# A change to a kernel

A Trainium2 kernel in raw Bass. Each change is traced through the code before it is run; then its result is given, and at the end why.

## The inputs

From the reference program:

~~~python
D_MODEL = 1024
BATCH = 1
SEQ = 1024
DEPTH = 2
GRID_W = 64
CTX_LEN = 256
N_EVEN = (DEPTH + 1) // 2
N_ODD = DEPTH // 2
NORM_EPS = 1e-6
CONV_WIDTH = D_MODEL // 2
CONV_TAPS = 3
RWKV_HEAD = 64
RWKV_HEADS = (D_MODEL // 2) // RWKV_HEAD
RWKV_WIDTH = RWKV_HEADS * RWKV_HEAD
DECAY_LORA = 64
ICLR_LORA = 64
RWKV_GN_EPS = 64e-5
A_COLS = 4 * CONV_WIDTH
RWKV_SHIFT_COLS = 3 * RWKV_WIDTH + DECAY_LORA + ICLR_LORA
RWKV_SPLITS = (RWKV_WIDTH, 2 * RWKV_WIDTH, 3 * RWKV_WIDTH, 3 * RWKV_WIDTH + DECAY_LORA)
EV_PROJ = A_COLS + RWKV_SHIFT_COLS + RWKV_WIDTH
EV_MIX = CONV_WIDTH + RWKV_WIDTH
MLA_HEADS = 8
QK_NOPE = 128
QK_ROPE = 64
V_HEAD = 128
Q_LORA = 384
KV_LORA = 256
MLA_WIDTH = MLA_HEADS * V_HEAD
Z_OFF = Q_LORA + KV_LORA + QK_ROPE
OD_PROJ = Z_OFF + MLA_WIDTH
SM_SCALE = (QK_NOPE + QK_ROPE) ** -0.5
ROPE_THETA = 10000.0
ROPE_PAIRS = QK_ROPE // 4
Q_BLOCK = 128
_first_inputs = first_inputs
_narrow_inputs = first_inputs
DEPTH_2 = 1
MIX_WIDTH = D_MODEL
def setup_inputs(seed=0):
    out = dict(first_inputs(seed))
    for name, value in second_inputs(seed + 1).items():
        if name != "x":
            out[name + "_2"] = value
    return out
def setup_inputs(seed=0):
    import zlib
    import numpy as np
    out = dict(_drawn_inputs(seed))
    spreads = {}
    factors = {}
    for name, (base, spread) in spreads.items():
        noise = np.random.default_rng([zlib.crc32(name.encode()), seed]).standard_normal(out[name].shape)
        drawn = base * np.exp(spread * noise) if base else spread * noise
        out[name] = jnp.asarray(drawn.astype(out[name].dtype))
    for name, factor in factors.items():
        out[name] = (out[name] * factor).astype(out[name].dtype)
    return out
~~~

## The kernel

This version passes the check below. Parts that the changes do not touch are left out, as marked.

~~~python
from contextlib import ExitStack
import concourse.bass as bass
from concourse import mybir
import numpy as np
F32 = mybir.dt.float32
F32R = mybir.dt.float32r
ALU = mybir.AluOpType
ACT = mybir.ActivationFunctionType
AX = mybir.AxisListType.X
P = 128
BANK = 512
D = 1024
# ... lines 13 to 19 left out
CH = 64
# ... lines 21 to 105 left out
def phase_start(g, x, ring, late):
    nc = g.nc
    NP, NW = FIRST_PAIRS, 5
# ... lines 109 to 112 left out
    done, rowed, turned, placed, biased = (g.sem(f"ada_{x}") for x in ("done", "rows_copied", "turned", "placed", "biased"))
# ... lines 114 to 271 left out
def phase_even_inputs(g, h, x_rows, ring, late):
# ... lines 273 to 281 left out
    tables, done = (g.sem(f"ev_{x}") for x in ("tables", "done"))
# ... lines 283 to 297 left out
    with ExitStack() as ctx:
# ... lines 299 to 309 left out
        MIX = {"lora": lora, "k": mk, "r": mr, "v": mv}
        mu_no = lambda kind, i: {"lora": 12, "k": 4 + i, "r": i, "v": 8 + i}[kind]
        seg_of = [(0, 1), (CTX, CTX + 3), (CTX + BANK, CTX + 3 + BANK)]
        with nc.Block() as block:
# ... lines 314 to 352 left out
            def _(pe):
                def lora_products(p, d, c):
# ... lines 355 to 364 left out
                    for x, r in enumerate((slice(0, 64), slice(64, 128))):
# ... lines 366 to 435 left out
            def _(act):
# ... lines 437 to 468 left out
                def sigmoids(p, d, c):
# ... lines 470 to 473 left out
                    for x, (dst, bias) in enumerate(((sw, "w0"), (ic, "a0"))):
                        act.wait_ge(lora_mm, 6 * u + 2 * c + x + 1)
                        A(dst[:, o:o + n], aux[x][:, 0:n], ACT.Sigmoid, bias=col(g, bias, 4 * d + p)).then_inc(sig, 1)
# ... lines 477 to 565 left out
            def _(dve):
# ... lines 567 to 588 left out
                def shift(kind, i):
                    n = at[kind, i]
                    s, mu, dst = shift_no(n), mu_no(kind, i), MIX[kind]
# ... lines 592 to 596 left out
                    for o, q, m in SEG_PAD:
                        stt(out=dst[:, o:o + m], in0=tmp[:, q - 1:q - 1 + m], scalar=hmu[:, mu:mu + 1], in1=dst[:, o:o + m],
# ... lines 599 to 603 left out
                def decay(p, d):
                    u = 2 * p + d
                    flip = slice(None, None, -1) if d else slice(None)
# ... lines 607 to 693 left out
                    dve.wait_ge(ksum, p + 1)
                    stt(out=t1[:], in0=t1[:], scalar=col(g, "r_k", p), in1=mr[:], op0=ALU.mult, op1=ALU.mult).then_inc(rksum, 1)
                    n = at["gb", p]
                    dve.wait_ge(y, 3 * p + 3)
                    for b, (o, m) in enumerate(GROUPS):
                        q = seg_of[b][1]
                        dve.wait_ge(done, NG * n + b + 1)
                        tt(res[:, o:o + m], ps[:, n % 2, b, 0:m], tmp[:, q - 1:q - 1 + m], ALU.mult).then_inc(byb, 1)
                    dve.wait_ge(z_out, NG * (p + 1))
                    dve.wait_ge(byb, NG * (p + 1))
                    tt(res[:], res[:], tmp[:, 0:T], ALU.mult).then_inc(gated, 1)
                    for c, (o, m) in enumerate(CH3):
                        dve.wait_ge(bon_mm, 3 * p + c + 1)
                        tt(t1[:, o:o + m], aux[c % 2][:, 0:m], mv[:, o:o + m], ALU.mult).then_inc(bon_out, 1)
        close_ring(g, ring)
        g.live += [*late.loaded, late.even, late.odd]
LEVELS = (2, 4, 8, 16)
@phase
def phase_scan(g):
    nc = g.nc
    NL = len(LEVELS)
    NB = T // P
# ... lines 716 to 723 stand in the diff
    yst = {(d, b): g.sem(f"sc_stored{d}{b}") for d in range(2) for b in range(2)}
    levels_ready = g.sem("sc_level_masks")
    consts, zeroed = g.sem("sc_consts"), g.sem("sc_zeroed")
    def done(eng, x, d, n, r=None):
        k = reps.get(x, 1)
        eng.wait_ge(S[x, d], n * k + (k if r is None else r + 1))
    def first_token(d, n):
        if d == 0:
            return P * n
        return P * (NBC - 1 - n) if n < NBC else CTX + P * (NB - 1 - n)
    HEADS = [(p, h) for h in range(2) for p in range(4)]
    ORDER = [(0, 1), (1, 0)]
    half = lambda x: slice(64 * x, 64 * x + 64)
    with ExitStack() as ctx:
        def sb(name, shape):
            return ctx.enter_context(nc.sbuf_tensor(f"sc_{name}", shape, F32))
        ar, bk, vt = sb("ar", [P, 3, 2, 4, 2, P]), sb("bk", [P, 2, 2, 4, 2, 2, CH]), sb("vt", [P, 2, 2, 4, P])
        M, UV = sb("M", [P, 2, 2, 2, 8, 2, CH]), sb("UV", [P, 2, 2, 2, 8, CH])
        Bt, MV, Zf = sb("Bt", [P, 2, 2, 2, BANK]), sb("MV", [P, 2, 2, BANK]), sb("Zf", [P, 2, 2, 8, CH])
        dg, Z, X, P5 = (sb(x, [P, 2, 8, 32]) for x in ("diag", "Z", "X", "P5"))
        mD, Pm = sb("mD", [P, 2, 8, CH]), sb("Pm", [P, 2, 8, CH])
        Zs = sb("Z_swapped", [P, 2, 4, 32])
        W = sb("W", [P, 2, BANK])
        St, tmp, y = sb("S", [P, 2, 4, CH]), sb("Stmp", [P, 2, 4, CH]), sb("y", [P, 2, 2, 4, P])
        m1, mx = sb("m1", [P, 2, 2, CH]), sb("mx", [P, 2, 2, 32])
        lmh = sb("lm_halves", [P, 2, NL, CH])
        lm, hm, am, eye = sb("lm", [P, 2, NL, 32]), sb("hm", [P, CH]), sb("am", [P, 2]), sb("eye", [P, 32])
        bAB = [ctx.enter_context(nc.psum_tensor(f"sc_bAB{d}", [P, 2 * BANK], F32)) for d in range(2)]
        bA, bB = ([b[:, BANK * x:BANK * x + BANK] for b in bAB] for x in range(2))
        bC, bD = ([ctx.enter_context(nc.psum_tensor(f"sc_b{x}{d}", [P, BANK], F32)) for d in range(2)] for x in "CD")
        CROSSED = [(j, q, crossed) for jj in range(4) for q in range(2) for j, crossed in ((jj, False), (jj + 4, True))]
        level_out = lambda d: bAB[d][:].rearrange("s (j c) -> s j c", j=8)[:, :, 0:32]
        with nc.Block() as block:
            @block.sync
            def _(sp):
# ... lines 759 to 764 stand in the diff
                                     g.arT[d].rearrange("c p k t -> c (p k) t")[:, :, at:at + P]).then_inc(ld[d, n % 2], 16)
                        if n >= 2:
                            done(sp, "trBK", d, n - 2)
                        for q in range(2):
                            to = at + CH * q
                            for x in range(2):
                                sp.dma_start(bk[:, n % 2, d, :, q, x ^ q], g.bkT[d][:, :, x, to:to + CH]).then_inc(ld[d, n % 2], 16)
                            sp.dma_start(vt[:, n % 2, d, :, half(1 - q)], g.vT[:, :, to:to + CH]).then_inc(ld[d, n % 2], 16)
                def store(n):
                    for d in range(2):
                        at = first_token(d, n)
# ... lines 776 to 783 stand in the diff
                        store(n - 1)
                    if n + 2 < NB:
                        load(n + 2)
                for d in range(2):
                    for b in range(2):
                        sp.wait_ge(yst[d, b], 16 * (NB // 2))
            @block.tensor
            def _(pe):
                mm = nc.tensor.matmul
                def settle():
                    pe.nop(nofuse=True)
                def gram(n, q):
                    for d in range(2):
                        if q == 0:
                            pe.wait_ge(ld[d, n % 2], 112 * (n // 2 + 1))
                            if n:
                                done(pe, "Pev", d, n - 1)
                                done(pe, "zf", d, n - 1)
                        else:
                            done(pe, "mk0", d, n)
                        settle()
                        for p in range(4):
                            for h in range(2):
                                r, c = half(h), half(q)
                                last = mm((bA, bB)[h][d][:, 128 * p:128 * p + 128], bk[r, n % 2, d, p, q].rearrange("c x t -> c (x t)"),
                                          ar[r, n % 3, d, p, :, c], start=True, stop=True)
                        last.then_inc(S[("g0", "g1")[q], d], 2)
                def turn_v(n):
                    for d in range(2):
                        done(pe, "mk1", d, n, 0)
                        for p in range(4):
                            last = nc.tensor.transpose(bA[d][:, 128 * p:128 * p + 128], vt[:, n % 2, d, p], g.ident[:])
                        last.then_inc(S["trV", d], 1)
                def turn_bk(n, x):
                    for d in range(2):
                        if x == 0:
                            done(pe, "mk1", d, n, 1)
                        else:
                            done(pe, "Vev", d, n)
                        for p in range(4):
                            last = nc.tensor.transpose((bB, bA)[x][d][:, 128 * p:128 * p + 128],
                                                       bk[:, n % 2, d, p, x].rearrange("c x t -> c (x t)"), g.ident[:])
                        last.then_inc(S["trBK", d], 1)
                def mask_v(n):
                    for d in range(2):
                        done(pe, "Vev", d, n)
                        done(pe, "BKev", d, n, 0)
                        settle()
                        for j in range(8):
                            for q in range(2):
                                k = half(1 - q)
                                last = mm(bB[d][half(q), 64 * j:64 * j + 64], M[k, n % 2, d, q, j, 0], UV[k, n % 2, d, q, j],
                                          start=True, stop=True)
                        last.then_inc(S["MV", d], 1)
                def level_p(n, l):
                    for d in range(2):
                        done(pe, "X", d, n, l)
                        if l == 0:
                            done(pe, "BKev", d, n, 1)
                            done(pe, "MVev", d, n)
                            done(pe, "blocks", d, n)
                        settle()
                        for j, q, crossed in CROSSED:
                            c, o = half(q), half(1 - q if crossed else q)
                            last = mm(bAB[d][o, 128 * j:128 * j + 32], mD[c, d, j], X[c, d, j], start=True, stop=True)
                        last.then_inc(S["P", d], 1)
                def level_z(n, l):
                    for d in range(2):
                        done(pe, "Pm", d, n, l)
                        done(pe, "Zs", d, n, 2 * l + 1)
                        settle()
                        for j, q, crossed in CROSSED:
                            o, c = half(q), half(1 - q if crossed else q)
                            last = mm(bAB[d][o, 128 * j:128 * j + 32], Pm[c, d, j], Zs[c, d, j - 4] if crossed else Z[c, d, j],
                                      start=True, stop=True)
                        last.then_inc(S["Z", d], 1)
                def last_p(n):
                    for d in range(2):
                        done(pe, "X", d, n, NL)
                        settle()
                        a, o = (0, 1) if d == 0 else (1, 0)
                        for j in range(8):
                            for q in range(2):
                                ra, ro = 64 * q + 32 * a, 64 * q + 32 * o
                                last = mm(bA[d][ro:ro + 32, 32 * j:32 * j + 32], M[ra:ra + 32, n % 2, d, q, j, 0, 32 * o:32 * o + 32],
                                          X[ra:ra + 32, d, j], start=True, stop=True, tile_position=(ra, ro))
                        last.then_inc(S["lastP", d], 1)
                def last_z(n):
                    for d in range(2):
                        done(pe, "Pev", d, n)
                        settle()
                        a, o = (0, 1) if d == 0 else (1, 0)
                        for j in range(8):
                            for q in range(2):
                                ra, ro = 64 * q + 32 * a, 64 * q + 32 * o
                                last = mm(bB[d][ra:ra + 32, 32 * j:32 * j + 32], P5[ro:ro + 32, d, j], Z[ro:ro + 32, d, j],
                                          start=True, stop=True, tile_position=(ro, ra))
                        last.then_inc(S["lastZ", d], 1)
                def state_w(n, e):
                    if n or e:
                        m, f = (n, 0) if e else (n - 1, 1)
                        for d in range(2):
                            done(pe, "snew", d, m, f)
                            done(pe, "y1", d, m, f)
                            done(pe, "y", d, m, f)
                    else:
                        pe.wait_ge(zeroed, 1)
                    settle()
                    for p in range(4):
                        for h in range(2):
                            for d in range(2):
                                o, c = 256 * h + 64 * p, half(ORDER[d][e])
                                last = mm((bC, bD)[h][d][c, o:o + 64], ar[half(h), n % 3, d, p, 0, c], St[half(h), d, p], start=True, stop=True)
                                if p == 3 and h == 1:
                                    last.then_inc(S["W", d], 1)
                def state_u(n, e):
                    for d in range(2):
                        done(pe, "Wev", d, n, 2 * e + 1)
                        if e == 0:
                            done(pe, "zf", d, n)
                    settle()
                    for j in range(8):
                        for d in range(2):
                            o, c = slice(64 * j, 64 * j + 64), half(ORDER[d][e])
                            last = mm(bC[d][c, o], Zf[c, n % 2, d, j], W[c, d, o], start=True, stop=True)
                            if j == 7:
                                last.then_inc(S["U", d], 1)
                def state_sums(n, e):
                    b = n % 2
                    for d in range(2):
                        done(pe, "Uev", d, n, e)
                    settle()
                    for p in range(4):
                        for h in range(2):
                            for d in range(2):
                                q, r, j = ORDER[d][e], half(h), 4 * h + p
                                mm(bD[d][r, 256 + 64 * p:320 + 64 * p], Bt[:, b, d, q, half(2 * p + h)], UV[:, b, d, q, j], start=True, stop=True)
                        for h in range(2):
                            for d in range(2):
                                q, r, j = ORDER[d][e], half(h), 4 * h + p
                                mm(bD[d][r, 64 * p:64 * p + 64], UV[:, b, d, q, j], M[:, b, d, q, j, 1], start=True, stop=True)
                def state_read(n, e):
                    settle()
                    for p in range(4):
                        for h in range(2):
                            for d in range(2):
                                c, r = half(ORDER[d][e]), half(h)
# ... lines 931 to 975 stand in the diff
                    if new:
                        last_z(n)
            @block.gpsimd
            def _(pool):
                pool.wait_ge(consts, 96)
                for n in range(NB):
# ... lines 982 to 988 stand in the diff
                                                    ALU.mult).then_inc(S["blocks", d], 1)
            @block.vector
            def _(dve):
                tt, stt = nc.vector.tensor_tensor, nc.vector.scalar_tensor_tensor
                flat = lambda t: t.rearrange("s j c -> s (j c)")
                def masked(n, q, h):
                    for d in range(2):
                        done(dve, ("g0", "g1")[q], d, n, h)
                        tt(M[:, n % 2, d, q, 4 * h:4 * h + 4].rearrange("s j k t -> s j (k t)"),
                           (bA, bB)[h][d][:].rearrange("s (j c) -> s j c", j=4),
                           m1[:, d].rearrange("s k t -> s (k t)").unsqueeze(1).broadcast_to([P, 4, 2 * CH]),
# ... lines 1000 to 1006 stand in the diff
                        tt(Z[:, d], Z[:, d], eye[:].unsqueeze(1).broadcast_to([P, 8, 32]), ALU.add).then_inc(S["Zbase", d], 1)
                    for d in range(2):
                        done(dve, "Zbase", d, n)
                        nc.vector.transpose(flat(X[:, d]), flat(Z[:, d])).then_inc(S["X", d], 1)
                def level_mask(n, l):
                    for d in range(2):
                        done(dve, "P", d, n, l)
                        tt(Pm[:, d].rearrange("s j (a c) -> s j a c", a=2),
                           level_out(d).unsqueeze(2).broadcast_to([P, 8, 2, 32]),
                           lmh[:, d, l].rearrange("s (a c) -> s a c", a=2).unsqueeze(1).broadcast_to([P, 8, 2, 32]),
                           ALU.mult).then_inc(S["Pm", d], 1)
                def level_add(n, l):
                    for d in range(2):
                        done(dve, "Z", d, n, l)
                        tt(Z[:, d], Z[:, d], level_out(d), ALU.add).then_inc(S["Zadd", d], 1)
                        done(dve, "Zadd", d, n, l)
                        nc.vector.transpose(flat(X[:, d]), flat(Z[:, d])).then_inc(S["X", d], 1)
                def inverse_diagonal(n):
                    for d in range(2):
                        tt(Zf[:, n % 2, d].rearrange("s j (a c) -> s j a c", a=2), Z[:, d].unsqueeze(2).broadcast_to([P, 8, 2, 32]),
                           hm[:].rearrange("s (a c) -> s a c", a=2).unsqueeze(1).broadcast_to([P, 8, 2, 32]), ALU.mult).then_inc(S["zdiag", d], 1)
                def inverse_corner(n):
                    for d in range(2):
# ... lines 1030 to 1033 left out
                        stt(out=z, in0=bB[d][:, 0:256].rearrange("s (j c) -> s j c", j=8), scalar=am[:, d:d + 1], in1=z,
                            op0=ALU.mult, op1=ALU.add).then_inc(S["zf", d], 1)
                def state_w(n, e):
                    for d in range(2):
                        c = half(ORDER[d][e])
                        done(dve, "W", d, n, e)
                        if e == 0:
                            done(dve, "MVev", d, n)
                        for h in range(2):
                            o = slice(256 * h, 256 * h + 256)
                            tt(W[c, d, o], (bC, bD)[h][d][c, o], MV[c, n % 2, d, o], ALU.add).then_inc(S["Wev", d], 1)
                def state_s(n, e):
                    for d in range(2):
                        done(dve, "YS", d, n, e)
                        tt(tmp[:, d].rearrange("c p i -> c (p i)"), St[:, d].rearrange("c p i -> c (p i)"),
                           bD[d][:, 256:512], ALU.add).then_inc(S["stmp", d], 1)
                    for d in range(2):
                        pc = g.PC[:, d, first_token(d, n) // CH + ORDER[d][e]]
                        done(dve, "stmp", d, n, e)
                        tt(St[:, d], tmp[:, d], pc.unsqueeze(2).broadcast_to([P, 4, CH]), ALU.mult).then_inc(S["snew", d], 1)
                def output(n, e):
                    for d in range(2):
                        yq = y[:, n % 2, d, :, half(ORDER[d][e])]
                        done(dve, "y1", d, n, e)
                        tt(yq, bD[d][:, 0:256].rearrange("c (p t) -> c p t", p=4), yq, ALU.add).then_inc(S["y", d], 1)
                nc.vector.memset(St[:], 0.0).then_inc(zeroed, 1)
                dve.wait_ge(consts, 96)
                for d in range(2):
                    tt(lmh[:, d].rearrange("s l (a c) -> s l a c", a=2), lm[:, d].unsqueeze(2).broadcast_to([P, NL, 2, 32]),
                       hm[:].rearrange("s (a c) -> s a c", a=2).unsqueeze(1).broadcast_to([P, NL, 2, 32]), ALU.mult).then_inc(levels_ready, 1)
                dve.wait_ge(levels_ready, 2)
                for n in range(NB + 1):
                    new, old = n < NB, n >= 1
# ... lines 1067 to 1093 stand in the diff
                    if old:
                        state_s(n - 1, 1)
                    if new:
                        inverse_corner(n)
                    if old:
                        output(n - 1, 1)
# ... lines 1100 to 1114 stand in the diff
                        for q in range(2):
                            k = half(1 - q)
                            cp(UV[k, n % 2, d, q].rearrange("s (h p) c -> s h p c", h=2),
                               bA[d][k].rearrange("s (p h c) -> s h p c", p=4, h=2)).then_inc(S["Vev", d], 1)
                def turned_bk(n, x):
                    for d in range(2):
                        done(act, "trBK", d, n, x)
                        cp(Bt[:, n % 2, d, x], (bB, bA)[x][d][:]).then_inc(S["BKev", d], 1)
                def masked_v(n):
                    for d in range(2):
                        done(act, "MV", d, n)
                        cp(MV[:, n % 2, d], bB[d][:]).then_inc(S["MVev", d], 1)
                def swapped(n, l):
                    for d in range(2):
                        if l == 0:
                            done(act, "Zbase", d, n)
                        else:
                            done(act, "Zadd", d, n, l - 1)
                        for q in range(2):
                            cp(Zs[half(1 - q), d], Z[half(q), d, 4:8]).then_inc(S["Zs", d], 1)
                def corner(n):
                    for d in range(2):
                        done(act, "lastP", d, n)
                        cp(P5[:, d].rearrange("s j c -> s (j c)"), bA[d][:, 0:256]).then_inc(S["Pev", d], 1)
                def state_u(n, e):
                    for d in range(2):
                        c = half(ORDER[d][e])
                        done(act, "U", d, n, e)
                        cp(UV[c, n % 2, d, ORDER[d][e]].rearrange("s j c -> s (j c)"), bC[d][c]).then_inc(S["Uev", d], 1)
                def output(n, e):
                    for d in range(2):
                        done(act, "YS", d, n, e)
# ... lines 1147 to 1173 stand in the diff
@phase
def phase_even_gate(g, mix, ring):
    nc = g.nc
    hi, lo = mix
    loaded = [g.sem(f"eg_loaded{p}") for p in range(4)]
    extra = [g.sem(f"eg_extra{p}") for p in range(4)]
    conv_in = [g.sem(f"eg_conv_in{j}") for j in range(2)]
    ysum, mean, cen, sq, var, logs, rs = (g.sem(f"eg_{x}") for x in ("ysum", "mean", "centred", "squares", "var", "logs", "rs"))
    normed, plus, gated = (g.sem(f"eg_{x}") for x in ("normed", "plus", "gated"))
    conv_hi, conv_lo, y_hi, y_lo = (g.sem(f"eg_{x}") for x in ("conv_hi", "conv_lo", "y_hi", "y_lo"))
    with ExitStack() as ctx:
        tin = ctx.enter_context(nc.sbuf_tensor("eg_in", [P, 4, 4, T], F32))
        conv = ctx.enter_context(nc.sbuf_tensor("eg_conv", [P, 2, T], F32))
        sqb = ctx.enter_context(nc.sbuf_tensor("eg_sq", [P, 2, T], F32))
        ps = [ctx.enter_context(nc.psum_tensor(f"eg_ps{j}", [P, 3 * BANK], F32)) for j in range(2)]
        tok = [(o, min(BANK, T - o)) for o in range(0, T, BANK)]
        with nc.Block() as block:
            @block.sync
            def _(sp):
                for p in range(4):
                    sp.dma_start(tin[:, p, 0], g.yT[0, :, p]).then_inc(loaded[p], 16)
                    sp.dma_start(tin[:, p, 1], g.yT[1, :, p]).then_inc(loaded[p], 16)
# ... lines 1196 to 1307 left out
    done, added = (g.sem(f"eo_{x}") for x in ("done", "added"))
# ... lines 1309 to 1386 left out
def phase_odd_inputs(g, xs, rs, shift, ql, kl, kr, ring, a0):
# ... lines 1388 to 1399 left out
    done, scaled, biased = (g.sem(f"oi_{x}") for x in ("done", "scaled", "biased"))
# ... lines 1401 to 1406 left out
    with ExitStack() as ctx:
# ... lines 1408 to 1419 left out
        with nc.Block() as block:
# ... lines 1421 to 1434 left out
            def _(pe):
                def sums_of(ready, count, src, chunks, cs, signal, freed):
                    for c in cs:
# ... lines 1438 to 1441 left out
                        nc.tensor.matmul(aux[c % 2][:, 0:n], g.ones[:], src[:, o:o + n], start=True, stop=True).then_inc(signal, 1)
# ... lines 1443 to 1586 left out
def phase_odd_heads(g, ql, kl, kr):
    nc = g.nc
    NP, NR, NO = 3, 4, 6
    CH3 = [(o, min(BANK, T - o)) for o in range(0, T, BANK)]
    LQ = [(0, BANK), (BANK, BANK)]
    UNITS = ([("kr", 0, o, n) for o, n in CH3] + [("qr", i, o, n) for i in range(4) for o, n in LQ]
# ... lines 1593 to 1607 left out
    with ExitStack() as ctx:
# ... lines 1609 to 1616 left out
        pp = ctx.enter_context(nc.psum_tensor("oh_pp", [P, NP, BANK], F32))
# ... lines 1618 to 1626 left out
        with nc.Block() as block:
            @block.sync
            def _(sp):
                for c, (name, i) in enumerate(CHUNKS):
                    src = g.ins["od_w_v"][:, i:i + 1] if name == "v" else dram[name][2 * i:2 * i + 2].rearrange("o p k m -> p o k m")
                    sp.dma_start(part(c, 2), src).then_inc(w_loaded[c], 16)
# ... lines 1633 to 1693 left out
            def _(act):
# ... lines 1695 to 1698 left out
                def square(u):
# ... lines 1700 to 1703 left out
                    src = kr[:, UNITS[u][2]:UNITS[u][2] + n] if kind(u) == "kr" else pp[:, upto(u, projected) % NP, 0:n]
                    A(sq[:, u % 2, 0:n], src, ACT.Square).then_inc(sqs, 1)
# ... lines 1706 to 1734 left out
            def _(dve):
                tt = nc.vector.tensor_tensor
                def evacuate(u):
                    x, i, o, n = UNITS[u]
                    name, scale = weight[x]
                    src = kr[:, o:o + n] if x == "kr" else pp[:, upto(u, projected) % NP, 0:n]
# ... lines 1741 to 1748 left out
                    nc.vector.tensor_scalar(raw[:, u % NR, 0:n], src, col(g, name), scale, ALU.mult, ALU.mult).then_inc(raws, 1)
# ... lines 1750 to 1787 left out
def phase_diff_attention(g, mix):
# ... lines 1789 to 1795 left out
    NE, NP, LAST = 3, 3, N + 6
# ... lines 1797 to 1806 left out
    with ExitStack() as ctx:
# ... lines 1808 to 1812 left out
        mx, nm, sm, rc = (sb(x, [P, 4, 2]) for x in ("mx", "nm", "sum", "rec"))
# ... lines 1814 to 1819 left out
        with nc.Block() as block:
# ... lines 1821 to 1850 left out
            def _(pe):
                def score(u):
# ... lines 1853 to 1859 left out
                    qs, d = slice(qt * P, qt * P + P), n - P
                    for o in range(0, n, BANK):
                        m = min(BANK, n - o)
                        for c in range(2):
                            r = slice(64 * c, 64 * c + 64)
# ... lines 1865 to 1976 left out
            def _(dve):
                tt, ts, stt = nc.vector.tensor_tensor, nc.vector.tensor_scalar, nc.vector.scalar_tensor_tensor
                def maximum(u):
                    n, b = P * tiles_of(u), u % 4
                    dve.wait_ge(scores, u + 1)
                    nc.vector.tensor_reduce(mx[:, b], area(u)[:, :, 0:n], AX, ALU.max).then_inc(maxed, 1)
                    dve.wait_ge(maxed, u + 1)
                    ts(nm[:, b], mx[:, b], -1.0, None, ALU.mult).then_inc(negated, 1)
# ... lines 1985 to 2028 left out
def phase_second_out(g, mix, h, ops, ssum, raw, ring, a0):
# ... lines 2030 to 2033 left out
    done, added = (g.sem(f"so_{x}") for x in ("done", "added"))
# ... lines 2035 to 2038 left out
    with ExitStack() as ctx:
# ... lines 2040 to 2045 left out
        first, second = slice(0, BANK), slice(BANK, LAT)
        close_ring(g, ring)
        with nc.Block() as block:
# ... lines 2049 to 2107 left out
            def _(dve):
                def low(op, j, src, n):
                    dve.wait_ge(hi_done, n)
                    nc.vector.tensor_tensor(op[:, 1, j], src, op[:, 0, j].bitcast(F32), ALU.subtract).then_inc(lo_done, 1)
# ... lines 2112 to 2145 left out
    done, added = (g.sem(f"oo_{x}") for x in ("done", "added"))
# ... lines 2147 to 2222 left out
def phase_mixer_inputs(g, xs, rs, ring, a0):
# ... lines 2224 to 2228 left out
    UNITS = ([(x, c, o) for x, c in TILES[:8] for o, _ in LQ] + [("v", i, 0) for i in range(8)]
# ... lines 2230 to 2233 left out
    NP, NR, NO = 3, 3, 4
# ... lines 2235 to 2238 left out
    S = {x: g.sem(f"mi_{x}") for x in (
        "v_hi", "v_lo", "tables", "gates_w", "padded", "row_sums", "row_logs", "col_sums", "col_logs", "rs", "rs_col",
        "proj", "evac", "squares", "sums", "logs", "roots", "summand", "rotated", "tables_w", "cos", "sin", "out_dve", "out_act", "weights",
        "e", "u1", "um1", "den", "recden", "lnu", "kahan", "eq", "sp", "w8", "tiny_ready",
        "conv", "ga", "gx", "sig_a", "sig_x", "tanh", "a", "igx", "a2", "m2", "lnm", "mult", "u", "h", "gelu", "gated", "ysq", "ysum",
        "ysums", "ylogs", "yrs", "ynorm")}
# ... lines 2245 to 2253 left out
    with ExitStack() as ctx:
# ... lines 2255 to 2264 left out
        pp = ctx.enter_context(nc.psum_tensor("mi_pp", [P, NP, BANK], F32))
# ... lines 2266 to 2268 left out
        E_, U1, UM, DEN, RD, LN, EQ, SP, GUARD = range(9)
        tn = lambda x: tiny[:, x]
        with nc.Block() as block:
# ... lines 2272 to 2307 left out
            def _(pe):
# ... lines 2309 to 2329 left out
                def gates(c, x):
# ... lines 2331 to 2335 left out
                    for h, (o, n) in enumerate(LQ):
                        for r in (slice(0, 64), slice(64, 128)):
# ... lines 2338 to 2497 left out
            def _(dve):
# ... lines 2499 to 2521 left out
                def evacuate(u):
                    x, i, o = UNITS[u]
                    dve.wait_ge(S["proj"], u + 1)
                    if x == "xr":
                        if i:
                            dve.wait_ge(S["conv"], 4 * i)
                        dst = xp[:, 3 + o:3 + o + BANK]
                    elif x == "gr":
                        dst = y[:, i, o:o + BANK]
                    else:
# ... lines 2532 to 2536 left out
                        dst = raw[:, h % NR]
                    tt(dst, pp[:, u % NP], rs[:, o:o + BANK], ALU.mult).then_inc(S["evac"], 1)
# ... lines 2539 to 2629 left out
def phase_latent_attention(g, mix, ring):
# ... lines 2631 to 2643 left out
    both = (slice(0, 64), slice(64, 128))
    with ExitStack() as ctx:
# ... lines 2646 to 2653 left out
        mx, nm, sm, rc = sb("mx", [P, 2, 2]), sb("nm", [P, 2]), sb("sum", [P, 2]), sb("rec", [P, 2])
# ... lines 2655 to 2662 left out
        with nc.Block() as block:
# ... lines 2664 to 2694 left out
            def _(pe):
                pe.wait_ge(kr_lo, 1)
                for s in range(NU + 2):
                    if s < NU:
                        h, qt = divmod(s, NQ)
                        j, qs = h % 2, slice(qt * P, qt * P + P)
# ... lines 2701 to 2704 left out
                        for c, (o, n) in enumerate(CHUNK):
                            ks, d = slice(o, o + n), ps[:, o:o + n]
# ... lines 2707 to 2767 left out
            def _(dve):
# ... lines 2769 to 2776 left out
                for s in range(NU + 2):
                    h, qt = divmod(s, NQ)
                    b = s % 2
                    if s < NU:
                        dve.wait_ge(most, s + 1)
                        nc.vector.tensor_reduce(mx[:, b, 0:1], ps[:, 0:2 * BANK], AX, ALU.max).then_inc(maxed, 1)
                        dve.wait_ge(scored, s + 1)
                        nc.vector.tensor_reduce(mx[:, b, 1:2], ps[:, 2 * BANK:T], AX, ALU.max).then_inc(maxed, 1)
                        dve.wait_ge(maxed, 2 * s + 2)
                        nc.vector.tensor_scalar(nm[:, b:b + 1], mx[:, b, 0:1], mx[:, b, 1:2], -1.0, ALU.max, ALU.mult).then_inc(negated, 1)
# ... lines 2787 to 2800 left out
def phase_ffn(g, h, ops, raw, rs, operands):
# ... lines 2802 to 2807 left out
    BANKS = ["Y", "Z", "Y", "X", "Y", "Z", "Y"]
# ... lines 2809 to 2816 left out
    sums, logs, rs_ready, done = (g.sem(f"ff_{x}") for x in ("sums", "logs", "rs", "done"))
# ... lines 2818 to 2824 left out
    with ExitStack() as ctx:
# ... lines 2826 to 2833 left out
        first, second = slice(0, BANK), slice(BANK, LAT)
# ... lines 2835 to 2838 left out
        bank_of = [{"Y": 0, "Z": 1, "X": 2}, {"Y": 5, "Z": 6, "X": 7}]
# ... lines 2840 to 2887 left out
        with nc.Block() as block:
# ... lines 2889 to 3013 left out
            def _(act):
# ... lines 3015 to 3025 left out
                def keep(dst, u, j, name, free, kept):
# ... lines 3027 to 3029 left out
                    else:
                        act.wait_ge(t_lo_done, 3 if dst is p5 else 1)
                    A(dst, bank(u, name), ACT.Copy).then_inc(kept, 1)
# ... lines 3033 to 3093 left out
                keep(p5, 0, P5, "Z", c22, p5_kept)
# ... lines 3095 to 3100 left out
                for u in range(1, NU):
# ... lines 3102 to 3109 left out
                    keep(p5, u, P5, "Z", c22, p5_kept)
# ... lines 3111 to 3127 left out
            def _(dve):
# ... lines 3129 to 3147 left out
                def corner(u, name, j, kept, mine, x_, half):
# ... lines 3149 to 3154 left out
                    tt(rows[x_][:, half], bank(u, name), {"X": p1, "Y": p5, "Z": u2}[name], ALU.add).then_inc(mine, 1)
# ... lines 3156 to 3237 left out
                for u in range(NU):
# ... lines 3239 to 3259 left out
                    corner(u, "X", P2, p1_kept, c11, 0, first)
# ... lines 3261 to 3273 left out
                    corner(u, "Z", P3, u2_kept, c12, 0, second)
# ... lines 3275 to 3300 left out
def build(nc, ins, out, debug=None, upto=99):
    g = G()
    g.nc, g.ins, g.out = nc, ins, out
# ... lines 3304 to 3307 left out
    g.dram = lambda name, shape: nc.dram_tensor(name, shape, F32, kind="ExternalOutput" if debug else "Internal").ap()
    with ExitStack() as ctx:
# ... lines 3310 to 3345 left out
        with ExitStack() as lat:
            with ExitStack() as streams:
# ... lines 3348 to 3358 left out
                kr = lat.enter_context(nc.sbuf_tensor("k_rope_raw", [P, T], F32))
# ... lines 3360 to 3387 left out
def lay_out(v):
# ... lines 3389 to 3421 left out
    ident = np.eye(P, dtype=f)
# ... lines 3423 to 3449 left out
def rotations():
# ... lines 3451 to 3469 left out
    both = lambda m: np.kron(np.eye(2, dtype=f), m)
    return {"perm_axial": both(perm), "cs_axial": np.concatenate([cs, cs]), "perm_rot": both(perm2),
            "cs_rot": np.concatenate([cs2, cs2])}
def scan_masks():
    f = np.float32
    s, t = np.arange(P)[:, None] % CH, np.arange(CH)[None, :]
    m1 = np.zeros((P, 2, 2, CH), f)
    m1[:, 0, 0], m1[:, 0, 1], m1[:, 1, 0], m1[:, 1, 1] = s < t, s <= t, s > t, s >= t
    r, c = np.arange(P)[:, None] % 32, np.arange(32)[None, :]
    mx = np.zeros((P, 2, 2, 32), f)
    pair = r // 2 == c // 2
    mx[:, 0, 0], mx[:, 0, 1], mx[:, 1, 0], mx[:, 1, 1] = pair & (r > c), pair & (r < c), pair & (r < c), pair & (r > c)
    lm = np.zeros((P, 2, len(LEVELS), 32), f)
    for i, b in enumerate(LEVELS):
        same = r // (2 * b) == c // (2 * b)
        lm[:, 0, i], lm[:, 1, i] = same & (r // b > c // b), same & (r // b < c // b)
    half = (np.arange(P) // 32) % 2
    return {"m1": m1, "mx": mx, "lm": lm, "hm": (half[:, None] == t // 32).astype(f),
            "am": np.stack([half == 0, half == 1], axis=1).astype(f), "eye32": (r == c).astype(f)}
def kernel(**inputs):
# ... lines 3490 to 3493 left out
    ins = {n: nc.dram_tensor(f"in_{n}", a.shape, F32, kind="ExternalInput").ap() for n, a in arrays.items()}
# ... lines 3495 to 3499 left out
~~~

## The check

Each version is built for the chip and then run in the instruction-level simulator with its race detector on. The run must end, and the outputs must be finite and agree with the reference within bounds. A version can fail by a data race, a semaphore race, a deadlock, NaN or inf, wrong values, a read of memory that it has not written, or a refusal by the build. The simulator fills memory that was never written with NaN and refuses most reads of bytes that still belong to an earlier tile.

## Change 1, to the kernel above

~~~diff
--- before.py
+++ after.py
@@ -716,8 +716,8 @@
     NBC = CTX // P
     names = ["g0", "g1", "trV", "trBK", "MV", "P", "Z", "lastP", "lastZ", "W", "U", "YS",
              "mk0", "mk1", "z0", "Zbase", "X", "Pm", "Zadd", "zdiag", "zf", "Wev", "stmp", "snew", "y",
-             "diag", "blocks", "Uev", "Vev", "BKev", "MVev", "Pev", "y1", "Zs"]
-    reps = {"Zs": 2 * NL, "g0": 2, "g1": 2, "mk0": 2, "mk1": 2, "Vev": 2, "blocks": 2, "trBK": 2, "BKev": 2, "P": NL, "Z": NL, "Pm": NL, "Zadd": NL, "X": NL + 1, "diag": 4,
+             "halves", "blocks", "Uev", "Vev", "BKev", "MVev", "Pev", "y1", "Zs"]
+    reps = {"Zs": 2 * NL, "g0": 2, "g1": 2, "mk0": 2, "mk1": 2, "Vev": 2, "blocks": 2, "trBK": 2, "BKev": 2, "P": NL, "Z": NL, "Pm": NL, "Zadd": NL, "X": NL + 1,
             "W": 2, "U": 2, "YS": 2, "Wev": 4, "Uev": 2, "stmp": 2, "snew": 2, "y1": 2, "y": 2}
     S = {(x, d): g.sem(f"sc_{x}{d}") for x in names for d in range(2)}
     ld = {(d, b): g.sem(f"sc_loaded{d}{b}") for d in range(2) for b in range(2)}
@@ -759,6 +759,8 @@
                 def load(n):
                     for d in range(2):
                         at = first_token(d, n)
+                        if n >= 2:
+                            done(sp, "g0", d, n - 2)
                         if n >= 3:
                             done(sp, "YS", d, n - 3)
                         sp.dma_start(ar[:, n % 3, d].rearrange("c p k t -> c (p k) t"),
@@ -776,8 +778,6 @@
                         done(sp, "y", d, n)
                         sp.dma_start(g.yT[d][:, :, at:at + P], y[:, n % 2, d]).then_inc(yst[d, n % 2], 16)
                 load(0)
-                for dst, src in ((m1, "m1"), (mx, "mx"), (lm, "lm"), (hm, "hm"), (am, "am"), (eye, "eye32")):
-                    sp.dma_start(dst[:], g.ins[src]).then_inc(consts, 16)
                 load(1)
                 for n in range(NB + 1):
                     if n >= 1:
@@ -931,45 +931,44 @@
                                 last = mm(bC[d][r, 64 * p:64 * p + 64], St[r, d, p], ar[r, n % 3, d, p, 1, c], start=True, stop=True)
                                 if p == 3 and h == 1:
                                     last.then_inc(S["YS", d], 1)
-                pe.wait_ge(consts, 96)
                 for n in range(NB + 1):
                     new, old = n < NB, n >= 1
                     if new:
                         gram(n, 0)
+                        gram(n, 1)
+                        turn_v(n)
+                        turn_bk(n, 0)
                     if old:
                         state_w(n - 1, 0)
                     if new:
-                        gram(n, 1)
-                        turn_v(n)
+                        mask_v(n)
+                        turn_bk(n, 1)
+                        level_p(n, 0)
                     if old:
                         state_u(n - 1, 0)
                     if new:
-                        turn_bk(n, 0)
-                        mask_v(n)
-                        turn_bk(n, 1)
+                        level_z(n, 0)
+                        level_p(n, 1)
                     if old:
                         state_sums(n - 1, 0)
                     if new:
-                        level_p(n, 0)
+                        level_z(n, 1)
                     if old:
                         state_read(n - 1, 0)
-                    if new:
-                        level_z(n, 0)
-                        level_p(n, 1)
-                        level_z(n, 1)
-                    if old:
-                        state_w(n - 1, 1)
                     if new:
                         level_p(n, 2)
                         level_z(n, 2)
                     if old:
-                        state_u(n - 1, 1)
+                        state_w(n - 1, 1)
                     if new:
                         level_p(n, 3)
                     if old:
+                        state_u(n - 1, 1)
+                    if new:
+                        level_z(n, 3)
+                    if old:
                         state_sums(n - 1, 1)
                     if new:
-                        level_z(n, 3)
                         last_p(n)
                     if old:
                         state_read(n - 1, 1)
@@ -982,7 +981,8 @@
                     for d in range(2):
                         if n:
                             done(pool, "P", d, n - 1, NL - 1)
-                        for q in range(2):
+                    for q in range(2):
+                        for d in range(2):
                             c = half(q)
                             done(pool, ("mk0", "mk1")[q], d, n)
                             nc.gpsimd.tensor_tensor(mD[c, d], M[c, n % 2, d, q, :, 0], hm[c].unsqueeze(1).broadcast_to([CH, 8, CH]),
@@ -1000,7 +1000,10 @@
                            ALU.mult).then_inc(S[("mk0", "mk1")[q], d], 1)
                 def base(n):
                     for d in range(2):
-                        done(dve, "diag", d, n)
+                        done(dve, "blocks", d, n)
+                        tt(dg[:, d], mD[:, d, :, 0:32], mD[:, d, :, 32:64], ALU.add).then_inc(S["halves", d], 1)
+                    for d in range(2):
+                        done(dve, "halves", d, n)
                         tt(Z[:, d], dg[:, d], mx[:, d, 1].unsqueeze(1).broadcast_to([P, 8, 32]), ALU.mult).then_inc(S["z0", d], 1)
                     for d in range(2):
                         done(dve, "z0", d, n)
@@ -1067,27 +1070,27 @@
                     if new:
                         masked(n, 0, 0)
                         masked(n, 0, 1)
+                        masked(n, 1, 0)
+                        masked(n, 1, 1)
                     if old:
                         state_w(n - 1, 0)
                     if new:
-                        masked(n, 1, 0)
-                        masked(n, 1, 1)
                         base(n)
                         level_mask(n, 0)
+                        level_add(n, 0)
+                        level_mask(n, 1)
+                        level_add(n, 1)
                     if old:
                         state_s(n - 1, 0)
                     if new:
-                        level_add(n, 0)
+                        level_mask(n, 2)
                     if old:
                         output(n - 1, 0)
                     if new:
-                        level_mask(n, 1)
-                        level_add(n, 1)
+                        level_add(n, 2)
                     if old:
                         state_w(n - 1, 1)
                     if new:
-                        level_mask(n, 2)
-                        level_add(n, 2)
                         level_mask(n, 3)
                         level_add(n, 3)
                         inverse_diagonal(n)
@@ -1100,15 +1103,6 @@
             @block.scalar
             def _(act):
                 cp = lambda o, i: nc.scalar.activation(o, i, ACT.Copy)
-                def diagonal(n):
-                    for q in range(2):
-                        for d in range(2):
-                            done(act, ("mk0", "mk1")[q], d, n)
-                            if n and q == 0:
-                                done(act, "z0", d, n - 1)
-                            for c in (2 * q, 2 * q + 1):
-                                k, a = slice(32 * c, 32 * c + 32), 32 * (c % 2)
-                                cp(dg[k, d], M[k, n % 2, d, q, :, 0, a:a + 32]).then_inc(S["diag", d], 1)
                 def turned_v(n):
                     for d in range(2):
                         done(act, "trV", d, n)
@@ -1147,27 +1141,28 @@
                         if e == 0 and n >= 2:
                             act.wait_ge(yst[d, n % 2], 16 * (n // 2))
                         cp(y[:, n % 2, d, :, half(ORDER[d][e])], bC[d][:, 0:256].rearrange("c (p t) -> c p t", p=4)).then_inc(S["y1", d], 1)
+                for dst, src in ((m1, "m1"), (mx, "mx"), (lm, "lm"), (hm, "hm"), (am, "am"), (eye, "eye32")):
+                    act.dma_start(dst[:], g.ins[src]).then_inc(consts, 16)
                 for n in range(NB + 1):
                     new, old = n < NB, n >= 1
                     if new:
-                        diagonal(n)
                         turned_v(n)
-                    if old:
-                        state_u(n - 1, 0)
-                    if new:
                         turned_bk(n, 0)
                         masked_v(n)
                         turned_bk(n, 1)
                         swapped(n, 0)
                     if old:
-                        output(n - 1, 0)
+                        state_u(n - 1, 0)
                     if new:
                         swapped(n, 1)
                         swapped(n, 2)
                     if old:
+                        output(n - 1, 0)
+                    if new:
+                        swapped(n, 3)
+                    if old:
                         state_u(n - 1, 1)
                     if new:
-                        swapped(n, 3)
                         corner(n)
                     if old:
                         output(n - 1, 1)
~~~

### Trace

1. Hunks in order.
- Names and reps: `"diag"` (reps 4) becomes `"halves"` (reps 1); the semaphore count is unchanged.
- `load`: adds `done(sp, "g0", d, n - 2)` before the `ar` DMA.
- Sync: the six constant loads leave.
- PE: `pe.wait_ge(consts, 96)` goes; gram 1, turn_v and turn_bk 0 precede `state_w(n-1,0)`; the old tile's state steps fall at other points. Banks bA, bB, bC, bD.
- Pool: the q and d loops swap around the mD writes.
- `base`: waits `blocks`, sums two halves of mD into dg, increments `halves`.
- DVE loop: reordered. ACT: `diagonal` removed, constant DMAs added, loop reordered.

2. Does the new dg hold the old values? The old copy put `M[k, n % 2, d, q, :, 0, a:a + 32]` into `dg[k]`, with a = 0 for partitions 0-31 and 64-95, and a = 32 for the others. Pool multiplies M[c,...,0] by hm, and `scan_masks` gives hm as `half == t // 32`. On partition 10, columns 0-31 of mD survive and 32-63 are zero; on partition 40, the reverse. The sum `mD[:, d, :, 0:32] + mD[:, d, :, 32:64]` is therefore the same 32 columns. Shapes are [P,8,32] on all three operands, and both SBUF inputs start at partition 0, so the VectorE quadrant hazard in the Trainium skill's VectorE page does not arise.

3. Is mD wholly written before the read? `blocks` is incremented once per q for each d, with reps 2, so `done(dve, "blocks", d, n)` waits for 2n+2: 2 at n=0, 12 at n=5, 20 at n=9. Both partition halves are in. Pool's new loop first waits P(n-1, 3) for both d, then emits q=0 d=0, q=0 d=1, q=1 d=0, q=1 d=1. Each d still gets exactly two increments.

4. Can Pool overwrite mD while DVE still sums it? Pool's write for n+1 waits P(n,3). P needs X, X needs Zbase, Zbase needs z0, and z0 is issued after `done(dve, "halves", d, n)`. The sum has completed by then. For dg itself, the next write by DVE follows `done(dve, "z0", d, n)`, which covers the read. The same-engine read after write, which the VectorE page says is not safe without a semaphore, has the `halves` wait.

5. Which waits vanish with `diagonal`? It waited mk0, mk1 and z0(n-1) on ACT. The first ACT write now is UV in `turned_v`, behind trV, which follows mk1. M's next overwrite, masked(n+2), also needed ACT's reads finished; those reads are gone, and Pool's reads are covered by DVE's `blocks` wait.

6. Constants on ACT: each of six DMAs adds 16, total 96; Pool and DVE wait for 96 before reading hm, m1, mx, lm, am and eye. PE's printed matmuls read bk, ar, vt, M, UV, mD, X, Pm, Z, Zs, P5, Zf, W, St, Bt and `g.ident`, none of them loaded on `consts`. Only the full total is awaited, so no partial count can mislead. A plain DMA from ACT is legal (HWDGE).

7. The load wait: ld gets 16 for ar plus 6×16, i.e. 112 per load. load(2) now waits g0 ≥ 2, so PE's wait for 112 has passed before ld[d,0] is raised again. For n=9, g0(7) is awaited. Could sync stall? At trip n it stores n-1, needing y of trip n, then loads n+2 needing g0(n), trBK(n) and YS(n-1), all in PE's trip n. Trip n+1 uses a load already issued. It advances.

8. PSUM banks bA and bB in the new PE order. gram 1 waits mk0 in full (both banks read). turn_v writes bA after mk1 count 2n+1, when DVE may still read bB, another bank. turn_bk 0 writes bB after 2n+2. mask_v rewrites bB after BKev 2n+1; turn_bk 1 rewrites bA after Vev. level_p 0 waits BKev 2n+2 and MVev. Later level writes wait Pm or X, each after DVE's read. last_p waits X at index NL, last_z waits Pev, the next gram waits Pev and zf. The skill's PSUM page demands separation by bank and quadrant; the waits give it for each d.

9. bC and bD: state_w waits snew, y1 and y of the previous half, so state_s, ACT output and DVE output have all finished reading. state_u waits Wev index 2e+1, both h reads. state_sums waits Uev, which also frees bC for state_read. Moving bAB work between these does not touch them.

10. Deadlock, trip n=1.
- DVE's four masked calls need only gram 0 and 1. PE then passes turn_v, turn_bk 0 and state_w(0,0); DVE adds W.
- ACT: Vev, BKev 0, MV from mask_v, BKev 1, Zs after Zbase. DVE base needs only Pool. PE level_p 0 goes.
- PE state_u(0,0) has Wev and zf(0). level_z 0 has Pm 0 and Zs; ACT takes U. level_add 0, level_p 1 and level_mask 1 follow.
- state_sums has Uev; level_z 1 has swapped 1, which ACT runs after state_u. state_read gives YS; DVE, past level_add 1, runs state_s.
- level_p 2, level_mask 2, level_z 2 with swapped 2. ACT output, DVE output, PE state_w(0,1), whose snew, y1 and y all precede any DVE wait on W 1.
- DVE level_add 2 has Z 2, issued before state_w. DVE state_w(0,1), level_p 3, level_mask 3; PE state_u(0,1); level_z 3 needs swapped 3, ahead of ACT state_u. Then Uev, state_sums, last_p after level_add 3, state_read, corner, last_z, state_s, inverse_corner, both outputs.
No cycle. Trip 0 omits the old steps; trip 10 has old steps alone in matching order.

11. Double buffers under the later state work. masked(n) overwrites M[n%2], last read by state_sums(n-2,1); DVE waited YS(n-2,1) in trip n-1. UV and Bt: ACT waited the same YS in its output. MV: the last reader state_w(n-2,1) precedes U, which ACT awaited. Zf: DVE's YS wait covers state_u. ar and bk keep YS(n-3) and trBK(n-2).

12. Single buffers: Zs is rewritten by swapped(l) after Zadd l-1, itself after Z l-1, its reader. swapped(n,0) follows corner's lastP(n-1). Pm is rewritten after Z. W's rewrite follows a later PE product than its reader, with YS also awaited. Z is rewritten in base after lastZ was awaited in inverse_corner's `zf` step; its printed head is left out (1030 to 1033) but unchanged.

13. Nothing found reaches a failure. The riskiest access is DVE's read of mD written by Pool, closed by `done(dve, "blocks", d, n)` before it and Pool's `done(pool, "P", d, n - 1, NL - 1)` after it. The forecast is that the version passes.

Verdict before the run: it passes the check (chance of passing: 91 in 100).

### Result

The version passed the check. It also gave the right result on a Trainium2 chip.

## Why change 1 passed

A near version failed with a semaphore race:

~~~text
SemaphoreRace: SP (I-4536) increments semaphore 168:sc_loaded00 from 112 to 128 and is not ordered after PE (I-4725)'s wait for it >= 112, which can be met by SP (I-4508) (incremented it to 16), SP (I-4509) (incremented it to 32), SP (I-4510) (incremented it to 48), SP (I-4511) (incremented it to 64), SP (I-4512) (incremented it to 80), SP (I-4513) (incremented it to 96), SP (I-4514) (incremented it to 112) and also by SP (I-4509) (incremented it to 32), SP (I-4510) (incremented it to 48), SP (I-4511) (incremented it to 64), SP (I-4512) (incremented it to 80), SP (I-4513) (incremented it to 96), SP (I-4514) (incremented it to 112) and this update: on hardware the wait may pass after either.
~~~

From that version to this one:

~~~diff
--- before.py
+++ after.py
@@ -760,4 +760,6 @@
                     for d in range(2):
                         at = first_token(d, n)
+                        if n >= 2:
+                            done(sp, "g0", d, n - 2)
                         if n >= 3:
                             done(sp, "YS", d, n - 3)
~~~

The easiest place to break was the shared count `ld[d, n % 2]`. Each load adds 7 × 16 = 112, and load(0) and load(2) use the same semaphore. At n = 2 the `n >= 3` wait on YS does not apply, and trBK is awaited only after the `ar` DMA. Without the new line, that first DMA has no wait.

The near version differs only there. Its message says SP's increment of `sc_loaded00` from 112 to 128 is not ordered after PE's wait for 112: six of load(0)'s increments plus this one also make 112. The instruction is likely the `ar` DMA of load(2), d = 0.

`done(sp, "g0", d, n - 2)` waits for 2, which PE's last matmul of gram(0, 0) posts after passing that wait. From n = 3 on, YS(n - 3) already follows gram(n - 2, 0) on PE, so by the code load(2), which SP issues in trip 0, is the load that needs the line.

The rule comes from the message; the Trainium skill's DMA page agrees that a later DMA's increments can fill an earlier count. The earlier passing kernel had the same unguarded `ar` DMA. Likely the constants loaded on SP between the loads, with `pe.wait_ge(consts, 96)`, hid it; no message shows how. The near version on a chip: not run.

The trace in hindsight. Step 7 decided it: "load(2) now waits g0 ≥ 2, so PE's wait for 112 has passed before ld[d,0] is raised again", which is the ordering the near version lacked. Step 7's counts recount correctly: 16 + 6 × 16 = 112, and g0 is 2 after gram(0, 0). Step 13 names the mD read as riskiest; the near run points at step 7's line. Step 12 rests partly on the left-out head of `inverse_corner`, as it says. The pass settles the order of the state steps and the mD, Z and bank reuse for the checker; the chip run gave a right result but does not by itself prove every ordering.

To carry over. When loads of two tiles share one semaphore and a change moves waits or DMAs around them, check for each first reuse, here load(2), that its first DMA is issued only after the consumer has passed the earlier count, or after all the increments which that count includes have arrived.
